# A change to a kernel

A Trainium2 kernel in raw Bass. Each change is traced through the code before it is run; then its result is given, and at the end why.

## The inputs

From the reference program:

~~~python
D_MODEL = 1024
BATCH = 1
SEQ = 256
DEPTH = 2
CHUNK = 64
N_EVEN = (DEPTH + 1) // 2
N_ODD = DEPTH // 2
EPS = 1e-6
ROPE_THETA = 10000.0
GM_GROUPS = 4
GM_GROUP_DIM = 128
GM_WIDTH = GM_GROUPS * GM_GROUP_DIM
GM_BLOCK = 128
MLA_HEADS = 8
MLA_Q_RANK = 384
MLA_KV_RANK = 256
MLA_NOPE = 64
MLA_ROPE = 32
MLA_V = 64
MLA_QK = MLA_NOPE + MLA_ROPE
ATTN_BLOCK = 128
EVEN_IN = 2 * GM_WIDTH + MLA_Q_RANK + MLA_KV_RANK + MLA_ROPE
EVEN_MIX = GM_WIDTH + MLA_HEADS * MLA_V
RET_HEADS = 4
RET_QK = 256
RET_V = 512
ODD_IN = 2 * RET_HEADS * RET_QK + 2 * RET_HEADS * RET_V
ODD_MIX = RET_HEADS * RET_V
D_FF = -(-8 * D_MODEL // (3 * 256)) * 256
D_FF_2 = 4096
LN_EPS = 1e-5
NORM_EPS = 1e-6
H_A = 4
DK_A = 128
DV_A = 128
CONV_K = 4
A_QK = H_A * DK_A
A_V = H_A * DV_A
H_B = 4
D_B = 128
B_PREV = 8
REL_CLIP = 128
B_W = H_B * D_B
H_C = 8
HKV_C = 2
G_C = H_C // HKV_C
D_C = 64
WINDOW = 128
C_PREV = WINDOW // CHUNK
C_Q = H_C * D_C
C_KV = HKV_C * D_C
N_BRANCH = 3
D_IN = sum(IN_SPLITS)
def setup_inputs(seed=0):
    out = dict(first_inputs(seed))
    for name, value in second_inputs(seed + 1).items():
        if name != "x":
            out[name + "_2"] = value
    return out
def setup_inputs(seed=0):
    import zlib
    import numpy as np
    out = dict(_drawn_inputs(seed))
    spreads = {}
    factors = {'mla_q_a_norm': 4.038,
     'mla_kv_a_norm': 2.821,
     'mla_k_norm': 3.88,
     'b_in_2': 8.0,
     'a_log_2': 4.578,
     'gdn_norm_g_2': 43.766,
     'rel_bias_2': 29.594,
     'sinks_2': 186.88,
     'b_gate_2': 8.0,
     'dt_bias_2': 2.832,
     'w_br_c_2': 2.714}
    for name, (base, spread) in spreads.items():
        noise = np.random.default_rng([zlib.crc32(name.encode()), seed]).standard_normal(out[name].shape)
        drawn = base * np.exp(spread * noise) if base else spread * noise
        out[name] = jnp.asarray(drawn.astype(out[name].dtype))
    for name, factor in factors.items():
        out[name] = (out[name] * factor).astype(out[name].dtype)
    return out
~~~

## The kernel

This version passes the check below. Parts that the changes do not touch are left out, as marked.

~~~python
from contextlib import ExitStack
import concourse.bass as bass
from concourse import mybir
import numpy as np
F32 = mybir.dt.float32
F32R = mybir.dt.float32r
U8 = mybir.dt.uint8
ALU = mybir.AluOpType
ACT = mybir.ActivationFunctionType
AX = mybir.AxisListType.X
NRAW, NHL, CW = 6, 5, 1024
ALPHA = float(4.0 ** 0.25)
# ... lines 13 to 16 left out
for _l in range(2):
    PACK += [(f"l1g{_l}", 8), (f"l1b{_l}", 8), (f"l2g{_l}", 8), (f"l2b{_l}", 8), (f"l3g{_l}", 8), (f"l3b{_l}", 8),
# ... lines 19 to 41 left out
def weight_order():
# ... lines 43 to 50 left out
    for l in range(2):
# ... lines 52 to 59 left out
        o += [(f"mw_o{l}", i) for i in range(8)]
# ... lines 61 to 95 left out
    def wait_ge(self, sig, *key):
        v = sig.of(*key)
        if self.seen.get(sig, 0) < v:
            self.seen[sig] = v
            self.e.wait_ge(sig.h, v)
# ... lines 101 to 139 left out
def lay_memory(nc, ctx, plan):
# ... lines 141 to 199 left out
    m.S, m.bb, m.pre, m.cv = c.get(4, 384), c.get(4, 384), c.get(4, 256), c.get(12, 256)
# ... lines 201 to 203 left out
    m.negd, m.st, m.sm, m.nr, m.zf = c.get(384), c.get(5, 8), c.get(22, 8), c.get(2, 16), c.get(4, 256)
# ... lines 205 to 211 left out
    m.mo_bank = [2, 3, 4, 5, 0, 1, 6, 7]
# ... lines 213 to 222 left out
SIGNALS = [
# ... lines 224 to 235 left out
    "ycen",
# ... lines 237 to 287 left out
def tensor_program(e, m):
# ... lines 289 to 315 left out
    def gemm_fm(name, i, out, ah, al, st=None):
# ... lines 317 to 329 left out
    def gemm_first(st, specs, wide=False, a=m.xx):
# ... lines 331 to 344 left out
    def gemm_tm(name, i0, outs, ah, al, K, kper, n, after=None, st=None):
# ... lines 346 to 382 left out
    def rms_stats(st, RT=False, last=1, bank=7):
# ... lines 384 to 387 left out
        b = take(bank, ("root", st))
# ... lines 389 to 397 left out
    def centre(st, bank):
        w.wait_ge(s["acc"], st, "c")
        b = take(bank, ("ctr", st))
# ... lines 401 to 433 left out
            tile(n, 7).then_inc(s["gemm"].h, s["gemm"].up(*keys[n]))
# ... lines 435 to 439 left out
    def ffn(st, wg, wu, wd, nt, kind, then, ln, at=0):
        def bank(j, g):
# ... lines 442 to 446 left out
        if kind == "ln":
            gemm_raw(st, lambda n: (wu if n % 2 else wg, n // 2, bank(n // 2, n % 2)), at)
        else:
            gemm_first(st, [(wu if g else wg, j, bank(j, g)) for j in range(2) for g in range(2)], wide=True)
        if kind == "rms":
            rms_stats(st, bank=3)
        for j in range(3 if kind == "ln" else 2, nt):
            if single(kind, j):
                gemm_fm(wg, j, bank(j, 0)[:, 0:256], xh, xl, st)
                gemm_fm(wu, j, bank(j, 1)[:, 0:256], xh, xl)
            else:
                gemm_wide(wg, j, bank(j, 0))
                gemm_wide(wu, j, bank(j, 1))
# ... lines 460 to 481 left out
    def attend(tag, nh, qf, kf, vf, S, PT, bks, put, ready, go, vready=()):
# ... lines 483 to 675 left out
    def hybrid(l):
# ... lines 677 to 867 left out
        st = f"t{l}"
        gemm_first(f"g{l}", [(f"mw_o{l}", n, take(m.mo_bank[n], ("xadd", st, n))[:, 0:256]) for n in range(3)], a=m.mx)
        for n in range(3, 8):
            gemm_fm(f"mw_o{l}", n, take(m.mo_bank[n], ("xadd", st, n))[:, 0:256], m.mx[:, :, 0, :], m.mx[:, :, 1, :])
# ... lines 872 to 899 left out
def scalar_program(e, m):
# ... lines 901 to 948 left out
    def rms_stats(st, RT=False, nxt=None, bank=7):
        w.wait_ge(s["stat"], st)
        w.wait_ge(s["acc"], st)
        e.activation(m.t8[2], ps[bank][:, 0:256], ACT.Sqrt, bias=m.epsc[:, 0:1]).then_inc(
# ... lines 953 to 959 left out
    def norm_tile(st, names, n, nz, bank):
        def square(k):
            w.wait_ge(s["ycen"] if k < nz else s["xadd"], st, k)
            e.activation(m.t8[k], x[:, k, :], ACT.Square).then_inc(s["xsq"].h, s["xsq"].up(st, k))
            if st != "end":
                e.activation(m.RX[:, k, 0, 0:256], x[:, k, :], ACT.Copy, scale=pk(names[0], k)).then_inc(
                    s["rxh"].h, s["rxh"].up(st, k))
        if n == nz - 1:
            prefetch(ACT.Sqrt)
            if st != "end":
                e.activation(m.RX[:, :, 0, 256], pk(names[0], 0, 8), ACT.Copy).then_inc(
                    s["rgh"].h, s["rgh"].up(st, 0))
                e.activation(m.RX[:, :, 0, 257], pk(names[1], 0, 8), ACT.Copy).then_inc(s["rgh"].h, s["rgh"].up(st))
            w.wait_ge(s["stat"], st, "c")
            e.activation(m.t8[7], ps[bank][:, 0:256], ACT.Copy, scale=4.0).then_inc(s["ctr"].h, s["ctr"].up(st))
            for k in range(nz):
                square(k)
        elif n >= nz:
            square(n)
# ... lines 979 to 1001 left out
    def ffn(st, wg, wu, wd, nt, kind, tile, bname=None):
# ... lines 1003 to 1010 left out
        if kind == "rms":
            produce(1)
            rms_stats(st, nxt=ACT.Silu, bank=3)
        def next_chunk(j):
# ... lines 1015 to 1017 left out
            elif j < 2:
# ... lines 1019 to 1021 left out
        for j in range(nt):
# ... lines 1023 to 1033 left out
            elif single(kind, j):
# ... lines 1035 to 1257 left out
    def hybrid(l):
# ... lines 1259 to 1281 left out
        for i in range(5):
# ... lines 1283 to 1292 left out
            elif i < 4:
# ... lines 1294 to 1460 left out
        for n in range(2, 8):
# ... lines 1462 to 1465 left out
            norm_tile(f"t{l}", (f"l2g{l}", f"l2b{l}"), n, 3, 1)
# ... lines 1467 to 1478 left out
    for l in range(2):
        names = f"l1g{l}", f"l1b{l}"
        ffn(f"s0{l}", f"sg0{l}", f"su0{l}", f"sd0{l}", 32, "ln" if l else "plain",
            lambda n: norm_tile(f"m{l}", names, n, 3, 4), "l3b0")
        layer_norm(f"m{l}", names)
        hybrid(l)
        layer_norm(f"t{l}", (f"l2g{l}", f"l2b{l}"))
        st, names = "s01" if l == 0 else "end", (f"l3g{l}", f"l3b{l}")
        ffn(f"t{l}", f"sg1{l}", f"su1{l}", f"sd1{l}", 32, "ln", lambda n: norm_tile(st, names, n, 3, 4), f"l2b{l}")
# ... lines 1488 to 1492 left out
def vector_program(e, m):
# ... lines 1494 to 1506 left out
        return ps[b][:, :].rearrange("p (a b) -> p a b", b=256)
    def both(dst, b):
        return e.tensor_reduce(dst, b[:, :].rearrange("p (a b) -> p b a", a=2), AX, ALU.add)
    def lower(c):
        cw = width(*ORDER[c])
        w.wait_ge(s["whi"], c)
        e.tensor_tensor(m.wlo[:, c % NHL, 0:cw], m.raw[:, c % NRAW, 0:cw], m.whi[:, c % NHL, 0:cw].bitcast(F32),
                        ALU.subtract).then_inc(s["wlo"].h, s["wlo"].up(c))
    def chunk(n=1):
        while done[1] < min(done[0] + NHL, len(ORDER)):
            lower(done[1])
            done[1] += 1
        done[0] += n
    def add_pair(st, p, alpha, gemm):
        v = x[:, 2 * p:2 * p + 2, :]
        w.wait_ge(s["gemm"], gemm[0], gemm[1] + p)
        e.scalar_tensor_tensor(v, v, alpha, two(p), ALU.mult, ALU.add).then_inc(s["xadd"].h, s["xadd"].up(st, p))
    def low(dst, src, hi, sig, *key):
        w.wait_ge(s[sig[0]], *key)
        e.tensor_tensor(dst, src, hi.bitcast(F32), ALU.subtract).then_inc(s[sig[1]].h, s[sig[1]].up(*key))
    def produce(n, ahead=0):
        for _ in range(n):
            if done[1] < min(done[0] + NHL + ahead, len(ORDER)):
                lower(done[1])
                done[1] += 1
    def residual(st):
        old = {"t0": "m0", "s01": "t0", "m1": "s01", "t1": "m1", "end": "t1"}.get(st)
        if old:
            w.wait_ge(s["xfull"], old, 7)
    def add_wide(st, n, alpha, gemm, bank):
        residual(st)
        v, b = x[:, n, :], ps[bank]
        w.wait_ge(s["gemm"], *gemm)
        e.scalar_tensor_tensor(v, v, alpha, b[:, 0:256], ALU.mult, ALU.add).then_inc(
            s["xadd"].h, s["xadd"].up(st, n, "part"))
        w.wait_ge(s["xadd"], st, n, "part")
        e.tensor_tensor(v, v, b[:, 256:512], ALU.add).then_inc(s["xadd"].h, s["xadd"].up(st, n))
    def add_one(st, n, alpha, gemm, bank):
        residual(st)
        v = x[:, n, :]
        w.wait_ge(s["gemm"], *gemm)
        e.scalar_tensor_tensor(v, v, alpha, ps[bank][:, 0:256], ALU.mult, ALU.add).then_inc(
            s["xadd"].h, s["xadd"].up(st, n))
    def lower_x(st, gname, k):
        if gname is None:
            low(xl[:, k, :], x[:, k, :], xh[:, k, :], ("xhi", "xlo"), st, k)
        else:
            w.wait_ge(s["xhi"], st, k)
            e.scalar_tensor_tensor(xl[:, k, :], x[:, k, :], pk(gname, k), xh[:, k, :].bitcast(F32),
                                   ALU.mult, ALU.subtract).then_inc(s["xlo"].h, s["xlo"].up(st, k))
    def rms_parts(st, gname, gemm):
        for p in range(4):
            if gemm is not None:
                add_pair(st, p, 1.0, gemm)
            for k in (2 * p, 2 * p + 1):
                lower_x(st, gname, k)
        if st == "e":
            produce(2)
        acc = m.sqs[0]
        w.wait_ge(s["xsq"], st, 1)
        e.tensor_tensor(acc, m.sqs[0], m.sqs[1], ALU.add).then_inc(s["acc"].h, s["acc"].up(st, 0))
        w.wait_ge(s["xsq"], st, 2)
        w.wait_ge(s["acc"], st, 0)
        e.tensor_tensor(acc, acc, m.sqs[2], ALU.add).then_inc(s["acc"].h, s["acc"].up(st, 1))
        w.wait_ge(s["xsq"], st, 3)
        w.wait_ge(s["acc"], st, 1)
        e.tensor_tensor(acc, acc, m.sqs[3], ALU.add).then_inc(s["acc"].h, s["acc"].up(st))
    def rms_tile(st, gname, n, gemm):
        add_wide(st, n, 1.0, gemm, 4 + n % 4)
        lower_x(st, gname, n)
        if gname is None or n in (0, 7):
            return
        w.wait_ge(s["xsq"], st, n)
        if n > 1:
            w.wait_ge(s["acc"], st, n - 1)
        e.tensor_tensor(m.t8[0], m.t8[0], m.t8[n], ALU.add).then_inc(
            s["acc"].h, s["acc"].up(st, n) if n < 6 else s["acc"].up(st))
    def rms_stats(st, RT=None):
        w.wait_ge(s["root"], st)
        e.reciprocal(R[:, 0, :], m.t8[2]).then_inc(s["rstd"].h, s["rstd"].up(st))
# ... lines 1587 to 1593 stand in the diff
        add(st, n, ALPHA if n < nz else 1.0, gemm, bank)
        if n == 1:
            w.wait_ge(s["xadd"], st, 1)
            e.tensor_tensor(m.t8[6], x[:, 0, :], x[:, 1, :], ALU.add).then_inc(s["acc"].h, s["acc"].up(st, "c"))
        if n == nz - 1:
            if st != "end":
                w.wait_ge(s["rgh"], st)
                for c in range(2):
                    t = e.tensor_tensor(m.RX[:, :, 1, 256 + c], pk(names[c], 0, 8), m.RX[:, :, 0, 256 + c].bitcast(F32),
                                        ALU.subtract)
                t.then_inc(s["rgl"].h, s["rgl"].up(st))
            w.wait_ge(s["ctr"], st)
            w.wait_ge(s["xadd"], st, n)
            for k in range(nz):
                v = x[:, k, :]
                e.tensor_tensor(v, v, m.t8[7], ALU.subtract).then_inc(s["ycen"].h, s["ycen"].up(st, k))
            for k in range(nz, 8):
# ... lines 1611 to 1626 stand in the diff
        w.wait_ge(s["ycen"] if k < nz else s["xadd"], st, k)
        if k > 1:
            w.wait_ge(s["ysum"], st, k - 1)
        e.tensor_tensor(R[:, 0, :], x[:, 0, :] if k == 1 else R[:, 0, :], x[:, k, :], ALU.add).then_inc(
            s["ysum"].h, s["ysum"].up(st, k))
    def squares(st, k):
        w.wait_ge(s["xsq"], st, k)
        if k > 1:
            w.wait_ge(s["sqsum"], st, k - 1)
        e.tensor_tensor(m.t8[0], m.t8[0], m.t8[k], ALU.add).then_inc(s["sqsum"].h, s["sqsum"].up(st, k))
    def raw_low(st, names, k):
        w.wait_ge(s["rxh"], st, k)
        e.scalar_tensor_tensor(m.RX[:, k, 1, 0:256], x[:, k, :], pk(names[0], k), m.RX[:, k, 0, 0:256].bitcast(F32),
                               ALU.mult, ALU.subtract).then_inc(s["rxl"].h, s["rxl"].up(st, k))
    def layer_norm(st, names):
        def centre(p):
            v = x[:, 2 * p:2 * p + 2, :]
            w.wait_ge(s["xsq"], st, 2 * p + 1)
            e.tensor_tensor(v, v, R[:, 0:1, :].broadcast_to([128, 2, 256]), ALU.subtract).then_inc(
                s["cen"].h, s["cen"].up(st, p))
        w.wait_ge(s["mean"], st)
        centre(0)
        w.wait_ge(s["stat"], st)
        w.wait_ge(s["msq"], st)
        e.tensor_tensor(m.t8[2], ps[7][:, 0:256], m.t8[1], ALU.subtract).then_inc(s["var"].h, s["var"].up(st))
        centre(1)
        w.wait_ge(s["root"], st)
        e.reciprocal(R[:, 1, :], m.t8[3]).then_inc(s["rstd"].h, s["rstd"].up(st))
        centre(2)
        if st != "end":
            chunk(4)
        for k in range(9):
            if k < 8:
                w.wait_ge(s["rstd"], st)
                w.wait_ge(s["cen"], st, k // 2)
                e.scalar_tensor_tensor(x[:, k, :], x[:, k, :], pk(names[0], k), R[:, 1, :], ALU.mult, ALU.mult).then_inc(
                    s["xnrm"].h, s["xnrm"].up(st, k))
            if k == 3:
                centre(3)
            if st == "end":
                continue
            if k:
                v = k - 1
                w.wait_ge(s["xhi"], st, v)
                e.scalar_tensor_tensor(xl[:, v, :], x[:, v, :], pk(names[1], v), xh[:, v, :].bitcast(F32), ALU.add,
                                       ALU.subtract).then_inc(s["xlo"].h, s["xlo"].up(st, v))
            if k in (3, 6, 8):
                produce(1)
        done[0] += 2
    def raw(dst, b, i, key, bias=None):
        w.wait_ge(s["gemm"], *key[0])
        e.tensor_copy(m.wgb[:, i, 0:1], b[:, 256:257])
        if bias is None:
            t = e.tensor_copy(m.wgb[:, i, 1:2], b[:, 257:258])
        else:
            t = e.tensor_tensor(m.wgb[:, i, 1:2], b[:, 257:258], bias, ALU.add)
        t.then_inc(s["wgb"].h, s["wgb"].up(*key[1]))
        w.wait_ge(s["wgb"], *key[1])
        e.scalar_tensor_tensor(dst, R[:, 0, :], m.wgb[:, i, 0:1], b[:, 0:256], ALU.mult, ALU.subtract).then_inc(
            s["rawm"].h, s["rawm"].up(*key[1]))
        w.wait_ge(s["rawm"], *key[1])
        e.tensor_tensor(dst, dst, R[:, 1, :], ALU.mult).then_inc(s["rawn"].h, s["rawn"].up(*key[1]))
    def ffn(st, wg, wu, wd, nt, kind, half, tile):
        rms = kind == "rms"
        def hidden(j):
            G, U = m.t1[:, j % 4, :], m.t2[:, j % 4, :]
            b = ps[first_bank(kind, j) + 1]
            if kind == "ln" and j < 3:
                raw(U, b, 2 * j + 1, ((wu, j), (st, j, 1)))
                w.wait_ge(s["silu"], st, j)
                w.wait_ge(s["rawn"], st, j, 1)
                e.scalar_tensor_tensor(U, U, m.wgb[:, 2 * j + 1, 1:2], G, ALU.subtract, ALU.mult).then_inc(
                    s["fmul"].h, s["fmul"].up(st, j))
                return
            w.wait_ge(s["gemm"], wu, j)
            if single(kind, j):
                w.wait_ge(s["silu"], st, j)
                e.scalar_tensor_tensor(U, G, half, b[:, 0:256], ALU.mult, ALU.mult).then_inc(
                    s["fmul"].h, s["fmul"].up(st, j))
                return
# ... lines 1707 to 1725 left out
        def next_chunk(j):
# ... lines 1727 to 1729 left out
            elif j < 2:
# ... lines 1731 to 1733 left out
        for j in range(nt):
# ... lines 1735 to 1742 left out
            elif not single(kind, j):
# ... lines 1744 to 1765 left out
    def attend(tag, nh, bias, S, st, bks, put, scale, go, sink=None, slope=None):
# ... lines 1767 to 2054 left out
    def hybrid(l):
# ... lines 2056 to 2224 left out
            for p in range(2):
                v = m.cv[:, 8 + 2 * p:10 + 2 * p, :]
                w.wait_ge(s["ddve"], l, "zo")
                w.wait_ge(s["dact"], l, "sqo", p)
                e.tensor_tensor(v, v, m.zf[:, 2 * p:2 * p + 2, :], ALU.mult).then_inc(
                    s["ddve"].h, s["ddve"].up(l, "oz", p))
            for p in range(2):
                v = m.cv[:, 8 + 2 * p:10 + 2 * p, :]
                yield from side.at(44 + p)
                w.wait_ge(s["dps"], l, "on", p)
                w.wait_ge(s["ddve"], l, "oz", p)
                e.tensor_tensor(v, v, two(pe4[p + 1]), ALU.mult).then_inc(s["ddve"].h, s["ddve"].up(l, "on", p))
                for k in (2 * p, 2 * p + 1):
                    low(h2[1][:, k, :], m.cv[:, 8 + k, :], h2[0][:, k, :], ("hhi", "hlo"), "a", l, k)
            flag.add("A")
        side.n = 0
        side.add(decay())
        side.add(delta())
        side.add(both())
        for i in range(4):
            chunk()
            if i < 3:
                conv(5 + i)
            side.step()
        for i in range(8, 12):
            chunk()
            if i > 8:
                conv(i - 1)
            side.step()
        for i in range(6):
            chunk()
            if i == 0:
                conv(11)
            if i == 1 and l == 0:
                w.wait_ge(s["lvm"], "in")
                e.tensor_copy(m.lvm[:, :, :], m.lvf).then_inc(s["set"].h, s["set"].up("lvm"))
            if i == 3:
                value(0)
            side.step()
        for i in range(8):
            chunk()
            if i == 0:
                value(1)
            side.step()
        def gates():
            for _ in range(2):
                chunk()
                side.step()
        for p in range(4):
            gates()
        side.until(lambda: "C" in flag)
        for p in range(4):
            chunk()
            v = m.mgs[p]
            w.wait_ge(s["gemm"], f"mw_br{l}", 8 + p)
            w.wait_ge(s["gate"], l, 2, p)
            e.tensor_tensor(v, v, two(p % 2), ALU.mult).then_inc(s["merge"].h, s["merge"].up(l, 2, p, 0))
            side.step()
        def branch(br, till):
            for p in range(4):
                gates()
                if br == 0 and p:
                    split(p - 1)
                side.until(lambda: till in flag)
                chunk()
                g, v = R[:, :, :], m.mgs[p]
                w.wait_ge(s["gemm"], f"mw_br{l}", br * 4 + p)
                w.wait_ge(s["gate"], l, br, p)
                e.tensor_tensor(g, g, two(1), ALU.mult).then_inc(s["merge"].h, s["merge"].up(l, br, p, 0))
                w.wait_ge(s["merge"], l, br, p, 0)
                e.tensor_tensor(v, v, g, ALU.add).then_inc(s["merge"].h, s["merge"].up(l, br, p, 1))
                side.step()
        def split(p):
            for k in (2 * p, 2 * p + 1):
                low(m.mx[:, k, 1, :], m.mgs[p][:, k % 2, :], m.mx[:, k, 0, :], ("xhi", "xlo"), f"g{l}", k)
        branch(1, "B")
        branch(0, "A")
        side.finish()
        split(3)
        chunk(3)
# ... lines 2305 to 2311 stand in the diff
    e.memset(m.epsc[:, 1:2], 1e-5).then_inc(s["set"].h, s["set"].up("e5"))
    e.memset(m.onm, 1.0 / 1024).then_inc(s["set"].h, s["set"].up("onm"))
    for p in range(4):
        w.wait_ge(s["trx"], "in", p)
        e.tensor_copy(x[:, 2 * p:2 * p + 2, :], two(p)).then_inc(s["xadd"].h, s["xadd"].up("in", p))
    for _ in range(2):
        lower(done[1])
        done[1] += 1
    even()
    rms_parts("f0", "nf0", ("ew_out", 4))
    ffn("f0", "fg0", "fu0", "fd0", 22, "rms", 1.0, lambda n, gemm: rms_tile("o", "nm1", n, gemm))
    odd()
    rms_parts("f1", "nf1", ("ow_out", 12))
    ffn("f1", "fg1", "fu1", "fd1", 22, "rms", 1.0, lambda n, gemm: rms_tile("s00", None, n, gemm))
    for l in range(2):
        st, names = f"m{l}", (f"l1g{l}", f"l1b{l}")
        ffn(f"s0{l}", f"sg0{l}", f"su0{l}", f"sd0{l}", 32, "ln" if l else "plain", 0.5,
            lambda n, gemm: norm_tile(st, names, n, 3, add_wide, gemm, n % 4))
        layer_norm(st, names)
        hybrid(l)
        layer_norm(f"t{l}", (f"l2g{l}", f"l2b{l}"))
        st, names = "s01" if l == 0 else "end", (f"l3g{l}", f"l3b{l}")
        ffn(f"t{l}", f"sg1{l}", f"su1{l}", f"sd1{l}", 32, "ln", 0.5,
            lambda n, gemm: norm_tile(st, names, n, 3, add_wide, gemm, n % 4))
        layer_norm(st, names)
    for hf in range(2):
        w.wait_ge(s["trx"], "out", hf, 0)
        e.tensor_copy(m.otm[:, 0, hf * 512:hf * 512 + 512], ps[4 + hf][:, :]).then_inc(s["ocpd"].h, s["ocpd"].up(hf))
def gpsimd_program(e, m):
    w = Waits(e)
    s = m.sig
    def pk(name, i=0, n=1):
        return m.pk[:, OFF[name] + i:OFF[name] + i + n]
    def norm(st, nt):
        for j in range(nt):
            g = m.t1[:, j % 4, :]
            w.wait_ge(s["silu"], st, j)
            w.wait_ge(s["rstd"], st)
            e.tensor_tensor(g, g, m.R[:, 0, :], ALU.mult).then_inc(s["fnrm"].h, s["fnrm"].up(st, j))
    def hybrid(l):
        def f8(v):
            return v[:, 0, :]
        def f24(v):
            return v[:, 0, :].rearrange("p (n h) -> p n h", h=4)
        def row(n):
            return m.rowc[:, ROW[n][0]:ROW[n][0] + ROW[n][1]]
        n_ = [0]
        def then(t, *key):
            key = key or (n_[0],)
            n_[0] += 1
            t.then_inc(s["spool"].h, s["spool"].up(l, *key))
            w.wait_ge(s["spool"], l, *key)
        W0, W1, W2, W3 = (f8(v) for v in (m.W0, m.W1, m.W2, m.W3))
        w.wait_ge(s["pdve"], l, "v", 0, 1)
        w.wait_ge(s["rowc"], l)
        then(e.tensor_tensor(f24(m.W0), m.BA[:, :, 4:8], row("dt").unsqueeze(1).broadcast_to([128, 2, 4]), ALU.add), "dt")
        w.wait_ge(s["sdve"], l, "y2")
        then(e.tensor_tensor(W1, W1, W3, ALU.mult))
        then(e.tensor_tensor(W2, W1, W1, ALU.mult))
        then(e.tensor_scalar(W3, W2, 2.0 / 17, 2.0 / 15, ALU.mult, ALU.add))
        for cf in (13, 11, 9, 7, 5, 3, 1):
            then(e.tensor_tensor(W3, W3, W2, ALU.mult))
            then(e.tensor_scalar(W3, W3, 2.0 / cf, None, ALU.add))
        then(e.tensor_tensor(W3, W3, W1, ALU.mult))
        w.wait_ge(s["sact"], l, "ea")
        w.wait_ge(s["sact"], l, "pos")
        then(e.tensor_tensor(W3, W3, f8(m.BG), ALU.add))
        then(e.tensor_tensor(f24(m.W2), f24(m.W3), m.EA[:, 0:1, 0:4].broadcast_to([128, 2, 4]), ALU.mult))
        then(e.tensor_scalar(f8(m.G), W2, -1.0, None, ALU.mult), "g")
        for n in range(2):
            for v in (m.T, m.TT):
                t = e.tensor_copy(v[:, 4 * n:4 * n + 4, :], m.ident.unsqueeze(1).broadcast_to([128, 4, 128]))
            t.then_inc(s["dpool"].h, s["dpool"].up(l, n))
    w.wait_ge(s["pk"], "in")
    w.wait_ge(s["cst"], "in")
    norm("f0", 22)
    norm("f1", 22)
    for l in range(2):
        hybrid(l)
def sync_program(e, m, ins, out):
# ... lines 2392 to 2463 left out
def lay_out(a):
# ... lines 2465 to 2491 left out
    for l in range(2):
# ... lines 2493 to 2511 left out
        d[f"mw_o{l}"] = fm(a["w_out_2"][l])
# ... lines 2513 to 2574 left out
~~~

## The check

Each version is built for the chip and then run in the instruction-level simulator with its race detector on. The run must end, and the outputs must be finite and agree with the reference within bounds. A version can fail by a data race, a semaphore race, a deadlock, NaN or inf, wrong values, a read of memory that it has not written, or a refusal by the build. The simulator fills memory that was never written with NaN and refuses most reads of bytes that still belong to an earlier tile.

## Change 1, to the kernel above

~~~diff
--- before.py
+++ after.py
@@ -1587,7 +1587,7 @@
         if RT is not None:
             w.wait_ge(s["root"], st, "T")
             e.reciprocal(RT, m.epsc[:, 2:4]).then_inc(s["rstd"].h, s["rstd"].up(st, "T"))
-    def norm_tile(st, names, n, nz, add, gemm, bank):
+    def norm_tile(st, names, n, nz, add, gemm, bank, late=False):
         if st != "end" and n >= nz:
             for k in range(nz) if n == nz else (n - 1,):
                 raw_low(st, names, k)
@@ -1611,16 +1611,19 @@
                 v = x[:, k, :]
                 e.scalar_tensor_tensor(v, v, ALPHA, m.t8[7], ALU.mult, ALU.subtract).then_inc(
                     s["ycen"].h, s["ycen"].up(st, k))
-                if k - nz + 1 < nz:
+                if k - nz + 1 < nz and not late:
                     total(st, k - nz + 1, nz)
-            for k in range(1, nz):
+            for k in range(1, 1 if late else nz):
                 squares(st, k)
-        elif nz <= n < 7:
+        elif nz <= n < 7 and not late:
             if n > nz:
                 squares(st, n - 1)
             total(st, n, nz)
         elif n == 7:
-            squares(st, 6)
+            for k in range(1 if late else 7, 7):
+                total(st, k, nz)
+            for k in range(1 if late else 6, 7):
+                squares(st, k)
             if st != "end":
                 raw_low(st, names, 7)
     def total(st, k, nz):
@@ -2305,7 +2308,7 @@
         for n in range(8):
             if n == 2:
                 chunk()
-            norm_tile(f"t{l}", (f"l2g{l}", f"l2b{l}"), n, 3, add_one, (f"mw_o{l}", n), m.mo_bank[n])
+            norm_tile(f"t{l}", (f"l2g{l}", f"l2b{l}"), n, 3, add_one, (f"mw_o{l}", n), m.mo_bank[n], late=True)
             if 3 <= n < 7:
                 chunk()
     e.memset(m.epsc[:, 0:1], 1e-6).then_inc(s["set"].h, s["set"].up("e6"))
~~~

### Trace

1. The hunks, in order.
 - Signature: `norm_tile` gains `late=False`.
 - At `n == nz - 1`: `total(st, k - nz + 1, nz)` is gated by `not late`, and `squares` runs over `range(1, 1)` when late. These touch R[:, 0, :], x[0..2], t8[0..2], `ysum` and `sqsum`.
 - At `nz <= n < 7`: the whole branch is skipped when late.
 - At `n == 7`: late runs `total` for k = 1..6, then `squares` for k = 1..6. They touch R[:, 0, :], x[0..6], t8[0..6], `ysum` and `sqsum`.
 - Call site: the `t{l}` normalisation passes `late=True`, with nz = 3, `add_one` and banks `m.mo_bank`.

2. Calls without late. `k - nz + 1 < nz and not late` is the old test. `range(1, nz)` is unchanged, `range(7, 7)` is empty, and `range(6, 7)` is the old `squares(st, 6)`. The `m{l}`, `s01` and `end` calls are therefore identical to before.

3. Counts for late. The old `total` calls were k = 1, 2 at n = 2 and then k = 3, 4, 5, 6 at n = 3..6, six in all. The new calls are k = 1..6 at n = 7. The old `squares` were 1, 2 at n = 2, then 3, 4, 5 at n = 4, 5, 6, then 6 at n = 7. The new ones are 1..6. Each signal still rises in the same key order and ends at the same value. The sums are the same additions in the same order, so arithmetic and increment counts hold.

4. Deadlock question: does anything needed for tiles 3..7 wait on the deferred sums? On ScalarE, `square(k)` waits for `ycen` or `xadd` only. On TensorE, the gemms of tiles 3..7 use `take(m.mo_bank[n], ...)` and m.mx. In the deferred code, `total` waits for `ycen`, `xadd` and its own previous `ysum`, while `squares` waits for `xsq` and its own previous `sqsum`. Each is raised by earlier VectorE work or by ScalarE squares that wait for `ycen` or `xadd`. `square(7)` needs `xadd` 7, which is issued at the head of the n = 7 call. No cycle appears in the printed lines.

5. Are the inputs of the deferred sums still intact at n = 7? x[0..2] are centred at n = 2 and then only read until `layer_norm`. x[3..6] are finished by `add_one`, and `total` waits for `xadd` at that k. t8[1..5] hold squares written by ScalarE, and `square(7)` writes t8[7], which no `squares` call reads. t8[6] was the `acc` operand, and `square(6)` replaces it before `squares(st, 6)`. Up to this point the data are right.

6. The removed calls also carried waits on VectorE's own results. The n = 2 call writes every later tile in this loop:
 `e.scalar_tensor_tensor(v, v, ALPHA, m.t8[7], ALU.mult, ALU.subtract).then_inc(s["ycen"]..., (st, k))` for k = 3..7.
 The next call, n = 3, runs `add_one`, which reads and rewrites `v = x[:, 3, :]`. Which wait says that the `ycen` write of x[3] has finished?

7. In the old order VectorE issued: ycen 3, total 1, ycen 4, total 2, ycen 5, 6, 7, squares 1, squares 2. `squares(st, 2)` contains `w.wait_ge(s["sqsum"], st, k - 1)`, a wait for the completion of `squares(st, 1)`. That instruction follows ycen 7 in the strictly FIFO VectorE queue. The old code thereby waited past all five scaled writes before touching x[3].

8. The new order at n = 2 is ycen 0, 1, 2, 3, 4, 5, 6, 7, with nothing after them. The n = 3 call then proceeds as follows.
 - `raw_low` for k = 0, 1, 2 waits for `rxh`. ScalarE raises that after `square(k)`'s wait for `ycen` k, so key 2 at most. That value is reached before ycen 3.
 - `add_one` calls `residual("t0")`, a wait for `xfull` of the previous normalisation, which is an old event.
 - `w.wait_ge(s["gemm"], *gemm)` waits for matmul (mw_o, 3). Its operands are m.mx and its bank is 5, and the printed issue line has no dependence on `ycen`. The body of `take` is left out, but it guards a PSUM bank.
 - The `scalar_tensor_tensor` on x[3] then issues.
 No `chunk()` stands between n = 2 and n = 3: one is before n = 2 and the next is after n = 3.

9. Does program order alone cover this? The Trainium skill, in its VectorE page, says that the DRAIN does not make a same-engine read-after-write safe, and that the compiler treats such a pair as needing a semaphore. It also reports that one intervening VectorE op removed the stale read on hardware; here ycen 4..7 and three `raw_low` instructions intervene. On silicon the value may well be right. The check, however, asks for ordering. The kernel's own idiom waits across distance too: `w.wait_ge(s["cen"], st, k // 2)` stands before each scaled write in `layer_norm`. The x[3] pair has no such wait left, so the suspicion stays open as an unordered write and read.

10. Tiles 4..7. At n = 4, `raw_low(st, names, 3)` waits for `rxh` 3. ScalarE raises it after waiting for `xadd` 3, which VectorE completes after ycen 7. From there on the scaled writes are covered, so only x[3] is exposed.

11. A second place is t8[1]. `layer_norm` on VectorE waits for `mean`, then `stat` and `msq`, and reads `m.t8[1]`, so another engine writes t8[1] under `msq`. Formerly `squares(st, 1)`, which reads t8[1], was issued before `total(st, 6)`, so anything following `ysum` 6 was safe. Now it follows `total(st, 6)`. If the mean path depends only on `ysum`, the new t8[1] is not ordered after that read. The scalar `layer_norm` lines are left out, so it cannot be settled whether a wait for the square sum precedes `msq`. This is a possible second race.

12. Legality and space. No new tile, shape, engine or memory is introduced, and all operands were already used by the same instructions.

13. Weighing. Values, counts and liveness hold. The earliest fault is in the first `t0` pass: the `ycen` write of x[3] and the `add_one` access to it lost the self-wait that `squares(st, 2)` supplied. It is present on every schedule, and the t8[1] reuse comes later and is less certain. The forecast is a data race. The remaining doubt is whether the detector accepts a same-engine pair with several instructions between, together with the unseen lines.

Verdict before the run: it fails with a data race (chance of passing: 17 in 100).

### Result

The version failed with a data race.

~~~text
RaceCondition: Single-core race (core 0)
READ(x) without proper synchronization with prior op WRITE(x) which is DVE instruction #1361, but this READ is only synchronized with DVE instructions through #1360.
Prior Instruction I-8627 : DVE TensorScalarPtr out=[dt.float32@x_set+768:[[2048, 128], [1, 256]]] in=[dt.float32@x_set+768:[[2048, 128], [1, 256]], 1.4142135623730951, dt.float32@t2_set+768:[[1024, 128], [1, 256]]] op0=AluOpType.mult reverse0=False op1=AluOpType.subtract reverse1=False apply_transpose=False is_tensor_scalar_addr=False is_scalar_tensor_tensor=True is_tensor_tensor_scan=False negate_second_output=False  update:S[s_ycen]++1
Current Instruction I-8639 : DVE TensorScalarPtr wait:S[s_gemm]>=401 out=[dt.float32@x_set+768:[[2048, 128], [1, 256]]] in=[dt.float32@x_set+768:[[2048, 128], [1, 256]], 1, dt.float32@ps5_set:[[512, 128], [1, 256]]] op0=AluOpType.mult reverse0=False op1=AluOpType.add reverse1=False apply_transpose=False is_tensor_scalar_addr=False is_scalar_tensor_tensor=True is_tensor_tensor_scan=False negate_second_output=False  update:S[s_xadd]++1
~~~

## Trying a fix

Steps 6 to 8 found this: I-8627 is the `ycen` write of x[3] (x_set+768), #1361, and I-8639 is `add_one` after `s_gemm` >= 401, synchronized through #1360 only. The repair here supplies a `ycen` wait; against step 11's possible t8[1] reuse it issues `squares` first.

~~~diff
--- before.py
+++ after.py
@@ -1592,4 +1592,6 @@
             for k in range(nz) if n == nz else (n - 1,):
                 raw_low(st, names, k)
+        if late and n >= nz:
+            w.wait_ge(s["ycen"], st, n)
         add(st, n, ALPHA if n < nz else 1.0, gemm, bank)
         if n == 1:
@@ -1621,8 +1623,8 @@
             total(st, n, nz)
         elif n == 7:
+            for k in range(1 if late else 6, 7):
+                squares(st, k)
             for k in range(1 if late else 7, 7):
                 total(st, k, nz)
-            for k in range(1 if late else 6, 7):
-                squares(st, k)
             if st != "end":
                 raw_low(st, names, 7)
~~~

Each late tile from 3 on now waits for its own scaled write, raised earlier by VectorE, so no cycle arises. `squares` reads t8[1] before `total(st, 6)` raises the last `ysum`, which covers a likely ScalarE reuse. No increment count changes, and non-late calls keep their order. The remaining risk is a left-out line that relied on an old wait, such as a reader of `ysum` or of R; it weighs little. Chance of passing: 85 in 100.

The patched version passed the check.

The run confirms the patch as a whole, in the simulator only, since the patched version was not run on a chip. The `ycen` wait cures the fault on x[3]; for tiles 4 to 7 it repeats order that `rxh` already gives. The swap was never tested alone and guesses at left-out ScalarE lines. It gives up a little freedom, as the totals now stand behind `w.wait_ge(s["xsq"], st, k)` for k up to 6.

## Why change 1 failed

The rule comes from the message: a VectorE read needs a wait or an explicit drain that covers VectorE's own earlier write of the same bytes.

Before the change `total(st, 2)` waited for `ysum` 1, issued after `ycen` 3, and `squares(st, 2)` waited for `sqsum` 1, issued after `ycen` 7. With `late=True` both calls move to n = 7, so neither wait stands before `add_one` reads x[3] at n = 3.

Likely only the checker objects: seven VectorE ops stand between the pair, more than the one that step 9 cites.

The trace in hindsight. Steps 6 to 8 decided it, and they hold. Step 7 is incomplete: `total(st, 2)`, waiting for `ysum` 1, already covered the x[3] write, besides `squares(st, 2)`. Step 9's doubt is settled: the checker rejects the pair with seven VectorE ops between.

Step 11 rested on left-out lines. The patched version moves `squares(st, 1)` ahead of `total(st, 6)`, so its pass does not show whether the check would have reported that second race. Step 8 left the body of `take` unseen; the message shows no ordering from it.

To carry over. When calls are moved later on VectorE, list the waits they carried on that engine's own results, and for each later read or rewrite of the same buffer find a remaining wait or explicit drain that reaches the last write, not the one before it, and for a rewrite the last read too.
